# A change to a kernel

A Trainium2 kernel in Tile. Each change is traced through the code before it is run; then its result is given, and at the end why.

## The inputs

From the reference program:

~~~python
D_MODEL = 1024
BATCH = 1
SEQ = 2048
DEPTH = 1
DEC_BATCH = 8
DEC_SEQ = 4
PAST_LEN = 16384
PAGE_SIZE = 128
D_POOL = D_MODEL // 4
POOL_WINDOWS = (2, 4, 8, 16)
N_POOL_GROUPS = len(POOL_WINDOWS)
POOL_GW = D_POOL // N_POOL_GROUPS
POOL_CTX = max(POOL_WINDOWS) - 1
D_RNN = D_MODEL // 2
RG_BLOCKS = 8
RG_BW = D_RNN // RG_BLOCKS
RNN_CONV = 4
RG_C = 8.0
XA_HEADS = 4
XA_HEAD_DIM = 64
D_XA = XA_HEADS * XA_HEAD_DIM
D_MIX = D_POOL + D_RNN + D_XA
D_IN = D_POOL + 2 * D_RNN + D_XA
N_MEM = 256
D_FF = 3 * D_MODEL
FFN_CONV = 3
EPS = 1e-6
kernel_name = "hybrid_pool_rglru_xattn_convffn_step"
~~~

The reference program's inputs, by name, type and shape:

~~~text
x_prompt: float32 [1, 2048, 1024]
x_sample: float32 [8, 4, 1024]
mem_prompt: float32 [1, 256, 1024]
state_pool: float32 [1, 8, 15, 256]
state_rnn_conv: float32 [1, 8, 3, 512]
state_rnn_h: float32 [1, 8, 512]
state_ffn_conv: float32 [1, 8, 2, 3072]
cache_mem_k: float32 [1, 8, 256, 4, 64]
cache_mem_v: float32 [1, 8, 256, 4, 64]
g_mix_norm: float32 [1, 1024]
w_in: float32 [1, 1024, 1536]
w_pool: float32 [1, 4, 64, 64]
pool_scale: float32 [1, 256]
rnn_conv_w: float32 [1, 4, 512]
rnn_conv_b: float32 [1, 512]
w_rg_a: float32 [1, 8, 64, 64]
b_rg_a: float32 [1, 512]
w_rg_x: float32 [1, 8, 64, 64]
b_rg_x: float32 [1, 512]
rg_lambda: float32 [1, 512]
g_mem_norm: float32 [1, 1024]
w_mem_k: float32 [1, 1024, 256]
w_mem_v: float32 [1, 1024, 256]
g_mix_out: float32 [1, 1024]
w_out: float32 [1, 1024, 1024]
g_ffn_norm: float32 [1, 1024]
w_ff_gate: float32 [1, 1024, 3072]
w_ff_up: float32 [1, 1024, 3072]
ffn_conv_w: float32 [1, 3, 3072]
ffn_conv_b: float32 [1, 3072]
w_ff_down: float32 [1, 3072, 1024]
g_final: float32 [1024]
~~~

## The kernel

This version passes the check below.

~~~python
from contextlib import ExitStack
import concourse.bass as bass
import concourse.tile as tile
from concourse import mybir
from concourse.masks import make_identity
from concourse._compat import with_exitstack
F32 = mybir.dt.float32
F32R = mybir.dt.float32r
I32 = mybir.dt.int32
AF = mybir.ActivationFunctionType
ALU = mybir.AluOpType
AX = mybir.AxisListType
P = 128
KD = 8
EPS = 1e-6
SEQ = 2048
NB = 8
NT = 4
ND = NB * NT
NMEM = 256
NF = 24
NCOL = [344, 344, 348, 348, 348, 348]
TOK = [(86, 4)] * 2 + [(116, 3)] * 4
COFF = [0, 344, 688, 1036, 1384, 1732]
NS = 6
NBLK = 3
WMAX = 348
PC = {}
_o = 0
for _n, _w in (("g_mix", 8), ("g_ffn", 8), ("g_fin", 8), ("g_mem", 8), ("g_out", 8), ("pscale", 2),
               ("rcw", 16), ("rcb", 4), ("ba", 4), ("bx", 4), ("lam", 4), ("fcw", 72), ("fcb", 24)):
    PC[_n] = _o
    _o += _w
NPC = _o
@with_exitstack
def hybrid_kernel(ctx: ExitStack, tc: tile.TileContext, I, O):
    nc = tc.nc
    V = nc.vector
    S = nc.scalar
    G = nc.gpsimd
    T = nc.tensor
    cp = ctx.enter_context(tc.tile_pool(name="cp", bufs=1))
    wp = ctx.enter_context(tc.tile_pool(name="wp", bufs=1, reuse_waits="tile"))
    dr = ctx.enter_context(tc.tile_pool(name="dr", bufs=1, space=bass.MemoryType.DRAM))
    ctx.enter_context(tc.manual_schedule(engines={mybir.EngineType.SP}))
    class Weave:
        def __init__(self):
            self.t = 0.0
            self.bg = []
        def add(self, gen, delay=0.0):
            self.bg.append([self.t + delay, gen])
        def tick(self, dt):
            self.t += dt
            for it in list(self.bg):
                if it[0] <= self.t:
                    self.step(it)
                    break
        def step(self, it):
            try:
                cost, wait = next(it[1])
                self.t += cost
                it[0] = self.t + wait
            except StopIteration:
                self.bg.remove(it)
        def drain(self):
            while self.bg:
                it = min(self.bg, key=lambda z: z[0])
                self.t = max(self.t, it[0])
                self.step(it)
    pv = cp.tile([P, NPC], F32, name="pv")
    S.dma_start(out=pv, in_=I["pv"])
    ident = cp.tile([P, P], F32, name="ident")
    make_identity(nc, ident)
    ones = cp.tile([P, 3], F32, name="ones")
    V.memset(ones[:, 0:1], 1.0 / 1024)
    V.memset(ones[:, 1:2], 1.0 / 512)
    V.memset(ones[:, 2:3], 1.0 / 256)
    bd_src = I["bd"].rearrange("p (c j) -> p c j", c=10)
    halo = cp.tile([P, NF, 2], F32, name="halo")
    def pcol(name, j):
        return pv[:, PC[name] + j:PC[name] + j + 1]
    lam = pv[:, PC["lam"]:PC["lam"] + 4]
    sp = cp.tile([P, 6, 4], F32, name="sp")
    nl, ab, yy, zz, z2, pp = (sp[:, i, :] for i in range(6))
    V.tensor_scalar(out=nl, in0=lam, scalar1=-1.0, scalar2=None, op0=ALU.mult)
    V.tensor_tensor(out=ab, in0=lam, in1=nl, op=ALU.max)
    S.activation(out=yy, in_=ab, func=AF.Exp, scale=-1.0)
    V.tensor_scalar(out=zz, in0=yy, scalar1=2.0, scalar2=None, op0=ALU.add)
    V.reciprocal(out=zz, in_=zz)
    V.tensor_tensor(out=zz, in0=zz, in1=yy, op=ALU.mult)
    V.tensor_tensor(out=z2, in0=zz, in1=zz, op=ALU.mult)
    V.tensor_scalar(out=pp, in0=z2, scalar1=1.0 / 17, scalar2=None, op0=ALU.mult)
    for c in (15, 13, 11, 9, 7, 5, 3):
        V.scalar_tensor_tensor(out=pp, in0=pp, scalar=1.0 / c, in1=z2, op0=ALU.add, op1=ALU.mult)
    V.scalar_tensor_tensor(out=pp, in0=pp, scalar=1.0, in1=zz, op0=ALU.add, op1=ALU.mult)
    V.tensor_scalar(out=nl, in0=nl, scalar1=0.0, scalar2=8.0, op0=ALU.max, op1=ALU.mult)
    sc8 = cp.tile([P, 4], F32, name="sc8")
    V.scalar_tensor_tensor(out=sc8, in0=pp, scalar=16.0, in1=nl, op0=ALU.mult, op1=ALU.add)
    def split(hi, lo, src):
        S.activation(out=hi, in_=src, func=AF.Copy)
        V.tensor_tensor(out=lo, in0=src, in1=hi.bitcast(F32), op=ALU.subtract)
    def load_w(src, name):
        st = wp.tile([P, 1024], F32, tag="stg", bufs=3, name="st_" + name)
        nc.sync.dma_start(out=st, in_=src)
        hi = wp.tile([P, 1024], F32R, tag="w", bufs=16, name="h_" + name)
        lo = wp.tile([P, 1024], F32R, tag="w", bufs=16, name="l_" + name)
        split(hi, lo, st)
        return hi, lo
    def rsqrt(rs, v, th):
        V.tensor_scalar(out=rs.bitcast(I32), in0=v.bitcast(I32), scalar1=-0.5, scalar2=1597463007.0,
                        op0=ALU.mult, op1=ALU.add)
        for _ in range(3):
            V.scalar_tensor_tensor(out=th, in0=rs, scalar=-0.5, in1=rs, op0=ALU.mult, op1=ALU.mult)
            V.tensor_tensor(out=th, in0=th, in1=v, op=ALU.mult)
            V.scalar_tensor_tensor(out=rs, in0=th, scalar=1.5, in1=rs, op0=ALU.add, op1=ALU.mult)
    def rms_stat(sq_list, one, tj, J, st, rs, name):
        m = len(sq_list) * J
        for h, L in enumerate(sq_list):
            for j in range(J):
                for i, q in enumerate(L):
                    T.matmul(st[:tj, 400 + h * J + j:401 + h * J + j], q[:, j * tj:(j + 1) * tj],
                             ones[:, one:one + 1], start=(i == 0), stop=(i == len(L) - 1))
        vv = cp.tile([P, 8], F32, tag="vv", bufs=2, name="vv" + name)
        th = cp.tile([P, 8], F32, tag="th", bufs=2, name="th" + name)
        V.tensor_scalar(out=vv[:tj, :m], in0=st[:tj, 400:400 + m], scalar1=EPS, scalar2=None, op0=ALU.add)
        rsqrt(rs[:tj, :m], vv[:tj, :m], th[:tj, :m])
    def rms_bcast(rs, H, n, tj, J, st, out):
        for h in range(H):
            for j in range(J):
                T.transpose(st[:, h, j * tj:(j + 1) * tj],
                            rs[:tj, h * J + j:h * J + j + 1].to_broadcast([tj, P]), ident[:tj, :tj])
        S.activation(out=out, in_=st[:, 0:H, 0:n], func=AF.Copy)
    def rms(sq_list, one, n, tj, J, st, out, name):
        rs = cp.tile([P, 8], F32, tag="rs", bufs=2, name="rs" + name)
        rms_stat(sq_list, one, tj, J, st[:, 0, :], rs, name)
        rms_bcast(rs, len(sq_list), n, tj, J, st, out)
    def mix_tile(b, grp):
        return dr.tile([P, 4, 2, NCOL[2 * b]], F32, name=f"mix{grp}{b}")
    mix_r = [mix_tile(b, "r") for b in range(NBLK)]
    mix_p = [mix_tile(b, "p") for b in range(NBLK)]
    xs = I["x"]
    def x_src(s):
        return xs[:, COFF[s] * 8:(COFF[s] + NCOL[s]) * 8].rearrange("p (k t) -> p k t", k=8)
    ps_cm = tc.tile_pool(name="ps", bufs=1, space=bass.MemoryType.PSUM, reuse_waits="tile")
    ps = ps_cm.__enter__()
    xp_cm = tc.tile_pool(name="xp", bufs=1, reuse_waits="tile")
    xp = xp_cm.__enter__()
    rsx = cp.tile([P, NS, 4], F32, name="rsx")
    XT = {}
    def psA(name):
        return ps.tile([P, 2, 512], F32, tag="A", bufs=2, name=name)
    def psC(name):
        return ps.tile([P, 512], F32, tag="C", bufs=4, name=name)
    def prep(src, n, g, name, parts=2):
        x = xp.tile([P, 8, n], F32, tag="x", bufs=1, name="x" + name)
        hi = xp.tile([P, 8, n], F32R, tag="xh", bufs=2, name="xh" + name)
        lo = xp.tile([P, 8, n], F32R, tag="xl", bufs=2, name="xl" + name)
        w = KD // parts
        for h in range(parts):
            nc.sync.dma_start(out=x[:, w * h:w * h + w, :], in_=src[:, w * h:w * h + w, :])
            for k in range(w * h, w * h + w):
                S.activation(out=hi[:, k, :], in_=x[:, k, :], func=AF.Copy, scale=pcol(g, k))
                V.scalar_tensor_tensor(out=lo[:, k, :], in0=x[:, k, :], scalar=pcol(g, k), in1=hi[:, k, :].bitcast(F32),
                                       op0=ALU.mult, op1=ALU.subtract)
        return x, hi, lo
    def proj2(w0, w1, x, n, name, wv):
        pt = psA(name)
        for j, (wh, wl) in enumerate((w0, w1)):
            for k in range(KD):
                ks = slice(k * P, (k + 1) * P)
                T.matmul(pt[:, j, 0:n], wh[:, ks], x[1][:, k, :], start=(k == 0), stop=False)
                T.matmul(pt[:, j, 0:n], wh[:, ks], x[2][:, k, :], start=False, stop=False)
                T.matmul(pt[:, j, 0:n], wl[:, ks], x[1][:, k, :], start=False, stop=(k == KD - 1))
                wv.tick(0.45)
        return pt
    def bcn(rb, p0, n):
        return rb[:, None, p0:n].to_broadcast([P, 2, n - p0])
    def g_stat(sq_list, one, tj, J, rs, name):
        rms_stat([sq_list], one, tj, J, psC("st" + name), rs, name)
        yield 0.11 * J * len(sq_list), 4.0
    def g_bcast(rs, n, tj, J, rb, name):
        st = psC("bc" + name)
        for j in range(J):
            T.transpose(st[:, j * tj:(j + 1) * tj], rs[:tj, j:j + 1].to_broadcast([tj, P]), ident[:tj, :tj])
        S.activation(out=rb, in_=st[:, 0:n], func=AF.Copy)
        yield 0.1 * J, 1.0
    def g_mix(o, nch, sqn, one, s, dst, g0, name):
        n = NCOL[s]
        tj, J = TOK[s]
        S.activation(out=sqn, in_=o, func=AF.Square)
        w = nch
        while w > 1:
            w //= 2
            G.tensor_tensor(out=sqn[:, 0:w, :], in0=sqn[:, 0:w, :], in1=sqn[:, w:2 * w, :], op=ALU.add)
        yield 0.0, 2.0 + 1.2 * nch
        rs = cp.tile([P, 8], F32, tag="rs", bufs=2, name="rs" + name)
        yield from g_stat([sqn[:, 0, :]], one, tj, J, rs, name)
        rb = xp.tile([P, n], F32, tag="rb2", bufs=1, name="rb" + name)
        yield from g_bcast(rs, n, tj, J, rb, name)
        for c in range(nch):
            V.scalar_tensor_tensor(out=o[:, c, :], in0=o[:, c, :], scalar=pcol("g_out", g0 + c), in1=rb,
                                   op0=ALU.mult, op1=ALU.mult)
        G.dma_start(out=dst, in_=o)
    with tc.tile_pool(name="rp", bufs=1, reuse_waits="tile") as rp, \
            tc.manual_schedule(engines={mybir.EngineType.PE}):
        wv = Weave()
        def tmp(name, shape):
            return rp.tile(shape, F32, tag="tmp", bufs=6, name=name)
        def squares(x, n, name):
            l = []
            for h in range(2):
                sq = rp.tile([P, 4, n], F32, tag="sq", bufs=2, name=f"sq{h}{name}")
                S.activation(out=sq, in_=x[:, 4 * h:4 * h + 4, :], func=AF.Square)
                G.tensor_tensor(out=sq[:, 0:2, :], in0=sq[:, 0:2, :], in1=sq[:, 2:4, :], op=ALU.add)
                G.tensor_tensor(out=sq[:, 0, :], in0=sq[:, 0, :], in1=sq[:, 1, :], op=ALU.add)
                l.append(sq[:, 0, :])
            return l
        def new_rb(name):
            return xp.tile([P, WMAX], F32, tag="rb", bufs=2, name="rb" + name)
        RB = {}
        def g_norm(x, s, name):
            n = NCOL[s]
            tj, J = TOK[s]
            l = squares(x, n, name)
            yield 0.0, 10.0
            yield from g_stat(l, 0, tj, J, rsx[:, s, :], name)
            RB[s] = new_rb(name)
            yield from g_bcast(rsx[:, s, :], n, tj, J, RB[s][:, 0:n], name)
        wkv = []
        msrc = I["mem"].rearrange("p (k t) -> p k t", k=8)
        mx = prep(msrc, NMEM, "g_mem", "m", 4)
        for i in range(4):
            wkv.append(load_w(I["wkv"][:, i * 1024:(i + 1) * 1024], f"wkv{i}"))
        rsm = cp.tile([P, 2], F32, name="rsm")
        msq = squares(mx[0], NMEM, "m")
        xq = {0: prep(x_src(0), NCOL[0], "g_mix", "r0")}
        wr = [load_w(I["w_in"][2 + c], f"wr{c}") for c in range(2)]
        wv.add(g_norm(xq[0][0], 0, "r0"), 13.0)
        pt = psA("pkv")
        for k in range(KD):
            wh, wl = wkv[k // 2]
            ks = slice((k % 2) * 512, (k % 2) * 512 + 512)
            for mc in range(2):
                ms = slice(mc * P, (mc + 1) * P)
                T.matmul(pt[:, mc, :], mx[1][:, k, ms], wh[:, ks], start=(k == 0), stop=False)
                T.matmul(pt[:, mc, :], mx[1][:, k, ms], wl[:, ks], start=False, stop=False)
                T.matmul(pt[:, mc, :], mx[2][:, k, ms], wh[:, ks], start=False, stop=(k == KD - 1))
            wv.tick(1.3)
        kv = xp.tile([P, 2, 512], F32, name="kv")
        kT = xp.tile([P, 2, NMEM], F32, name="kT")
        def g_kv(pt):
            yield from g_stat(msq, 0, 128, 2, rsm, "m")
            for mc in range(2):
                S.activation(out=kv[:, mc, :], in_=pt[:, mc, :], func=AF.Copy, scale=rsm[:, mc:mc + 1])
            G.dma_start(out=O["kv"], in_=kv.rearrange("p c f -> p (c f)"))
            yield 0.0, 5.0
            for pr in range(2):
                pk = psC(f"pkT{pr}")
                for mc in range(2):
                    T.transpose(pk[:, mc * P:(mc + 1) * P], kv[:, mc, pr * P:(pr + 1) * P], ident)
                S.activation(out=kT[:, pr, :], in_=pk[:, 0:NMEM], func=AF.Copy)
            yield 0.5, 0.0
        wv.add(g_kv(pt))
        bdg = rp.tile([P, 8, P], F32, name="bdg")
        S.dma_start(out=bdg, in_=bd_src[:, 2:10, :])
        h_prev = rp.tile([P, 4], F32, name="hcar")
        V.memset(h_prev, 0.0)
        h0 = rp.tile([P, 4, NB], F32, name="h0")
        S.dma_start(out=h0, in_=I["h0"].rearrange("p (c b) -> p c b", c=4))
        xrd = rp.tile([P, 4, NB, 7], F32, name="xrd")
        S.dma_start(out=xrd, in_=I["conv"].rearrange("p (c b t) -> p c b t", c=4, b=NB))
        wr += [load_w(I["w_in"][2 + c], f"wr{c}") for c in range(2, 8)]
        xr_prev = {}
        def t0(z):
            return z[:, :, 0:ND].rearrange("p c (b t) -> p c b t", t=NT)[:, :, :, 0]
        def g_gates(s, c2, n, st):
            xc, r, ii = st["xc"], st["r"], st["i"]
            dec = s == 0
            for c in (2 * c2, 2 * c2 + 1):
                for d, (dst, bias) in enumerate(((r, "ba"), (ii, "bx"))):
                    pg = psC(f"pg{s}{c}{d}")
                    T.matmul(pg[:, 0:n], bdg[:, 4 * d + c, :], xc[:, c, :], start=True, stop=True)
                    S.activation(out=dst[:, c, :], in_=pg[:, 0:n], func=AF.Sigmoid, bias=pcol(bias, c))
                V.tensor_scalar(out=r[:, c, :], in0=r[:, c, :], scalar1=sc8[:, c:c + 1], scalar2=None, op0=ALU.mult)
                yield 1.2, 2.0
            if c2 == 1:
                th, a = st["th"], st["a"] = tmp(f"th{s}", [P, 4, n]), tmp(f"a{s}", [P, 4, n])
                S.activation(out=th, in_=r, func=AF.Tanh)
                S.activation(out=a, in_=r, func=AF.Exp, scale=-1.0)
                S.activation(out=r, in_=a, func=AF.Square)
                V.scalar_tensor_tensor(out=th, in0=r, scalar=1.0, in1=th, op0=ALU.add, op1=ALU.mult)
                S.activation(out=th, in_=th, func=AF.Sqrt)
                G.tensor_tensor(out=ii, in0=ii, in1=xc, op=ALU.mult)
                V.tensor_tensor(out=ii, in0=ii, in1=th, op=ALU.mult)
                if dec:
                    d0 = rp.tile([P, 4, NB], F32, name="d0")
                    V.tensor_tensor(out=d0, in0=t0(a), in1=h0, op=ALU.mult)
                    V.tensor_tensor(out=t0(ii), in0=t0(ii), in1=d0, op=ALU.add)
                    V.memset(t0(a), 0.0)
        for s in range(NS):
            n = NCOL[s]
            dec = s == 0
            p0 = ND if dec else 0
            npr = n - p0
            b, hb = divmod(s, 2)
            x = xq.pop(s)
            if s + 1 < NS:
                xq[s + 1] = prep(x_src(s + 1), NCOL[s + 1], "g_mix", f"r{s + 1}")
                if s:
                    wv.add(g_norm(xq[s + 1][0], s + 1, f"r{s + 1}"), 3.0)
            st = {k: tmp(f"{k}{s}", [P, 4, n]) for k in ("xc", "r", "i")}
            xc = st["xc"]
            for c2 in range(2):
                pt = proj2(wr[2 * c2], wr[2 * c2 + 1], x, n, f"pr{s}{c2}", wv)
                if s == 0 and c2 == 0:
                    while s not in RB:
                        wv.tick(0.5)
                    wv.add(g_norm(xq[1][0], 1, "r1"), 3.0)
                rb = RB[s]
                xr = rp.tile([P, 2, 3 + WMAX], F32, tag="xr", bufs=3, name=f"xr{s}{c2}")
                if dec:
                    V.memset(xr[:, :, 0:3], 0.0)
                else:
                    V.tensor_copy(xr[:, :, 0:3], xr_prev[c2])
                V.tensor_tensor(out=xr[:, :, 3:3 + npr], in0=pt[:, :, p0:n], in1=bcn(rb, p0, n), op=ALU.mult)
                if dec:
                    for j in range(2):
                        V.tensor_tensor(out=xrd[:, 2 * c2 + j, :, 3:7],
                                        in0=pt[:, j, 0:ND].rearrange("p (b t) -> p b t", t=NT),
                                        in1=rb[:, 0:ND].rearrange("p (b t) -> p b t", t=NT), op=ALU.mult)
                xr_prev[c2] = xr[:, :, npr:npr + 3]
                for j in range(2):
                    c = 2 * c2 + j
                    V.tensor_scalar(out=xc[:, c, p0:n], in0=xr[:, j, 3:3 + npr], scalar1=pcol("rcw", 4 * c + 3),
                                    scalar2=pcol("rcb", c), op0=ALU.mult, op1=ALU.add)
                    for i in range(3):
                        V.scalar_tensor_tensor(out=xc[:, c, p0:n], in0=xr[:, j, i:i + npr],
                                               scalar=pcol("rcw", 4 * c + i), in1=xc[:, c, p0:n],
                                               op0=ALU.mult, op1=ALU.add)
                    if dec:
                        xcd = xc[:, c, 0:ND].rearrange("p (b t) -> p b t", t=NT)
                        V.tensor_scalar(out=xcd, in0=xrd[:, c, :, 3:7], scalar1=pcol("rcw", 4 * c + 3),
                                        scalar2=pcol("rcb", c), op0=ALU.mult, op1=ALU.add)
                        for i in range(3):
                            V.scalar_tensor_tensor(out=xcd, in0=xrd[:, c, :, i:i + NT],
                                                   scalar=pcol("rcw", 4 * c + i), in1=xcd,
                                                   op0=ALU.mult, op1=ALU.add)
                wv.add(g_gates(s, c2, n, st), 4.0)
            g = tmp(f"g{s}", [P, 4, n])
            for c2 in range(2):
                pt = proj2(wr[4 + 2 * c2], wr[5 + 2 * c2], x, n, f"pq{s}{c2}", wv)
                V.tensor_tensor(out=g[:, 2 * c2:2 * c2 + 2, :], in0=pt[:, :, 0:n], in1=bcn(rb, 0, n), op=ALU.mult)
            while "a" not in st:
                wv.tick(0.5)
            S.activation(out=g, in_=g, func=AF.Gelu_apprx_tanh)
            a, ii = st["a"], st["i"]
            for c in range(4):
                V.tensor_tensor_scan(out=xc[:, c, p0:n], data0=a[:, c, p0:n], data1=ii[:, c, p0:n],
                                     initial=h_prev[:, c:c + 1], op0=ALU.mult, op1=ALU.add)
                if dec:
                    V.tensor_tensor_scan(out=xc[:, c, 0:ND], data0=a[:, c, 0:ND], data1=ii[:, c, 0:ND],
                                         initial=0.0, op0=ALU.mult, op1=ALU.add)
            V.tensor_copy(h_prev, xc[:, :, n - 1])
            if dec:
                hs = rp.tile([P, 4, NB], F32, name="hs")
                V.tensor_copy(hs, xc[:, :, 0:ND].rearrange("p c (b t) -> p c b t", t=NT)[:, :, :, NT - 1])
                G.dma_start(out=O["h_s"], in_=hs.rearrange("p c b -> p (c b)"))
                G.dma_start(out=O["conv_s"], in_=xrd.rearrange("p c b t -> p (c b t)"))
            if s == NS - 1:
                cpo = rp.tile([P, 4, 3], F32, name="cpo")
                for c2 in range(2):
                    V.tensor_copy(cpo[:, 2 * c2:2 * c2 + 2, :], xr_prev[c2])
                G.dma_start(out=O["h_p"], in_=h_prev)
                G.dma_start(out=O["conv_p"], in_=cpo.rearrange("p c t -> p (c t)"))
            V.tensor_tensor(out=g, in0=g, in1=xc, op=ALU.mult)
            wv.add(g_mix(g, 4, st["th"], 1, s, mix_r[b][:, :, hb, :], 2, f"o{s}"), 8.0)
        wv.drain()
    with tc.tile_pool(name="pp", bufs=1, reuse_waits="tile") as rp, \
            tc.manual_schedule(engines={mybir.EngineType.PE}):
        wv = Weave()
        def tmp(name, shape):
            return rp.tile(shape, F32, tag="tmp", bufs=2, name=name)
        wq = [load_w(I["w_in"][c], f"wq{c}") for c in (10, 11)]
        xq = {0: prep(x_src(0), NCOL[0], "g_mix", "p0")}
        wq += [load_w(I["w_in"][c], f"wq{c}") for c in (0, 1)]
        def cache(nm):
            l = []
            for i in range(4):
                t = wp.tile([P, 2, 2, NMEM], F32, tag="w", bufs=16, name=f"{nm}{i}")
                nc.sync.dma_start(out=t, in_=I[nm][:, i * 1024:(i + 1) * 1024].rearrange(
                    "p (b c m) -> p b c m", b=2, c=2))
                l.append(t)
            return l
        lo_, hi_ = slice(0, 64), slice(64, 128)
        def half(h):
            return slice(64 * (h % 2), 64 * (h % 2) + 64)
        def g_pool(s, n, npr, p0, df):
            b, hb = divmod(s, 2)
            op = rp.tile([P, 2, n], F32, tag="ox", bufs=3, name=f"op{s}")
            for ch in range(2):
                pP = psC(f"pP{s}{ch}")
                T.matmul(pP[:, 0:n], bdp[:, ch, :], df[:, ch, :], start=True, stop=True)
                S.activation(out=op[:, ch, :], in_=pP[:, 0:n], func=AF.Copy, scale=pcol("pscale", ch))
                yield 0.6, 0.0
            yield from g_mix(op, 2, tmp(f"sqp{s}", [P, 2, n]), 2, s, mix_p[b][:, 0:2, hb, :], 0, f"p{s}")
        def softmax(sv, e, m4, w, nh):
            for v, i in sv:
                V.tensor_reduce(out=m4[:w, i:i + v.shape[1]], in_=v, op=ALU.max, axis=AX.X)
            V.tensor_scalar(out=m4[:w, 0:nh], in0=m4[:w, 0:nh], scalar1=-0.125, scalar2=None, op0=ALU.mult)
            for v, i in sv:
                for h in range(v.shape[1]):
                    S.activation(out=e[:w, i + h, :], in_=v[:, h, :], func=AF.Exp, bias=m4[:w, i + h:i + h + 1],
                                 scale=0.125, accum_out=m4[:w, 4 + i + h:5 + i + h])
            V.reciprocal(out=m4[:w, 8:8 + nh], in_=m4[:w, 4:4 + nh])
            for h in range(nh):
                V.tensor_scalar(out=e[:w, h, :], in0=e[:w, h, :], scalar1=m4[:w, 8 + h:9 + h], scalar2=None,
                                op0=ALU.mult)
        def g_attn(s, n, npr, p0, q):
            b, hb = divmod(s, 2)
            PT = rp.tile([P, 2, 4, WMAX], F32, tag="PT", bufs=1, name=f"PT{s}")
            ox = rp.tile([P, 2, n], F32, tag="ox", bufs=3, name=f"ox{s}")
            aw = 104 if p0 else 116
            es = {}
            def score(j):
                c0 = j * aw
                w = min(aw, npr - c0)
                sv = []
                for hh in range(2):
                    pS = psC(f"pS{s}{j}{hh}").rearrange("p (c m) -> p c m", c=2)
                    for c in range(2):
                        T.matmul(pS[:w, c, :], q[half(hh), c, p0 + c0:p0 + c0 + w], kT[half(hh), c, :],
                                 start=True, stop=True)
                    sv.append((pS[:w], 2 * hh))
                e = rp.tile([P, 4, NMEM], F32, tag="e", bufs=2, name=f"e{s}{j}")
                m4 = rp.tile([P, 12], F32, tag="m4", bufs=3, name=f"m4{s}{j}")
                softmax(sv, e, m4, w, 4)
                es[j] = (e, c0, w)
            def transp(j):
                e, c0, w = es[j]
                for mc in range(2):
                    pT = psC(f"pT{s}{j}{mc}")
                    for h in range(4):
                        T.transpose(pT[:, h * w:(h + 1) * w], e[:w, h, mc * P:(mc + 1) * P], ident[:w, :w])
                    V.tensor_copy(PT[:, mc, :, c0:c0 + w], pT[:, 0:4 * w].rearrange("p (h t) -> p h t", h=4))
            score(0)
            yield 1.5, 0.0
            score(1)
            yield 1.5, 5.5
            transp(0)
            yield 0.9, 0.0
            score(2)
            yield 1.5, 1.0
            transp(1)
            yield 0.9, 5.5
            transp(2)
            yield 0.9, 1.5
            for c in range(2):
                pV = psC(f"pV{s}{c}")
                for mc in range(2):
                    for hh in range(2):
                        T.matmul(pV[half(hh), 0:npr], kv[:, mc, 256 + c * P + hh * 64:320 + c * P + hh * 64],
                                 PT[:, mc, 2 * hh + c, 0:npr], start=(mc == 0), stop=(mc == 1))
                S.activation(out=ox[:, c, p0:n], in_=pV[:, 0:npr], func=AF.Copy)
                yield 2.2, 0.0
            if p0:
                yield from g_dec(q, ox)
            yield from g_mix(ox, 2, tmp(f"sqx{s}", [P, 2, n]), 2, s, mix_p[b][:, 2:4, hb, :], 6, f"x{s}")
        def g_dec(q, ox):
            qd = q[:, :, 0:ND].rearrange("p c (b t) -> p c b t", t=NT)
            qf = []
            for hb2 in range(2):
                qz = tmp(f"qz{hb2}", [P, 4 * 272 + 64])
                G.memset(qz, 0.0)
                qv = qz[:, 64 * hb2:64 * hb2 + 1088].rearrange("p (b c m) -> p b c m", b=4, c=2)
                for hh in range(2):
                    for c in range(2):
                        V.tensor_copy(qv[half(hh), :, c, 4 * hh:4 * hh + 4], qd[half(hh), c, 4 * hb2:4 * hb2 + 4])
                qf.append(qz)
            yield 0.0, 4.0
            pS = psC("pSd")
            for i in range(2 * NB):
                T.matmul(pS[:, 0:NMEM], qf[i // 8][:, (i % 8) * P:(i % 8 + 1) * P], kc[i // 4][:, i // 2 % 2, i % 2, :],
                         start=(i == 0), stop=(i == 2 * NB - 1))
            e = rp.tile([P, 4, NMEM], F32, tag="e", bufs=2, name="ed")
            m4 = rp.tile([P, 12], F32, tag="m4", bufs=3, name="m4d")
            softmax([(pS[:, None, 0:NMEM], 0)], e, m4, P, 1)
            yield 6.5, 3.5
            pT = psC("pTd")
            for mc in range(2):
                T.transpose(pT[:, mc * P:(mc + 1) * P], e[:, 0, mc * P:(mc + 1) * P], ident)
            V.tensor_copy(e[:, 1, :], pT[:, 0:NMEM])
            yield 0.2, 1.5
            pV = psC("pVd")
            for bb in range(NB):
                for c in range(2):
                    for mc in range(2):
                        T.matmul(pV[:, (c * NB + bb) * 8:(c * NB + bb) * 8 + 8],
                                 vc[bb // 2][:, bb % 2, mc, c * P:(c + 1) * P],
                                 e[:, 1, mc * P + bb * 16 + c * 8:mc * P + bb * 16 + c * 8 + 8],
                                 start=(mc == 0), stop=(mc == 1))
            pvv = pV[:, 0:16 * NB].rearrange("p (c b h t) -> p c b h t", c=2, b=NB, h=2)
            for hh in range(2):
                for c in range(2):
                    V.tensor_copy(ox[half(hh), c, 0:ND].rearrange("p (b t) -> p b t", t=NT), pvv[half(hh), c, :, hh, :])
            yield 2.0, 0.0
        u_prev = None
        for s in range(NS):
            n = NCOL[s]
            tj, J = TOK[s]
            dec = s == 0
            p0 = ND if dec else 0
            npr = n - p0
            rb = new_rb(f"p{s}")
            for _ in g_bcast(rsx[:, s, :], n, tj, J, rb[:, 0:n], f"p{s}"):
                pass
            if s + 1 < NS:
                xq[s + 1] = prep(x_src(s + 1), NCOL[s + 1], "g_mix", f"p{s + 1}")
            x = xq.pop(s)
            q = rp.tile([P, 2, WMAX], F32, tag="q", bufs=2, name=f"q{s}")
            pt = proj2(wq[0], wq[1], x, n, f"pq{s}", wv)
            V.tensor_tensor(out=q[:, :, 0:n], in0=pt[:, :, 0:n], in1=bcn(rb, 0, n), op=ALU.mult)
            if dec:
                kc, vc = cache("kc"), cache("vc")
            wv.add(g_attn(s, n, npr, p0, q), 1.8)
            u = rp.tile([P, 2, 15 + WMAX], F32, tag="u", bufs=2, name=f"u{s}")
            if s == 0:
                V.memset(u[:, :, 0:15], 0.0)
            else:
                V.tensor_copy(u[:, :, 0:15], u_prev)
            u_prev = u[:, :, npr:npr + 15]
            pt = proj2(wq[2], wq[3], x, n, f"pu{s}", wv)
            V.tensor_tensor(out=u[:, :, 15:15 + npr], in0=pt[:, :, p0:n], in1=bcn(rb, p0, n), op=ALU.mult)
            wa = rp.tile([P, 2, 15 + WMAX], F32, tag="wa", bufs=1, name=f"wa{s}")
            wb = rp.tile([P, 2, 15 + WMAX], F32, tag="wb", bufs=1, name=f"wb{s}")
            df = rp.tile([P, 2, n], F32, tag="df", bufs=1, name=f"df{s}")
            if s == 0:
                invw = rp.tile([P, 2], F32, name="invw")
                for ch in range(2):
                    for hf in range(2):
                        V.memset(invw[64 * hf:64 * hf + 64, ch:ch + 1], 1.0 / (2 << (2 * ch + hf)))
                icnt = rp.tile([P, 2, 15], F32, name="icnt")
                S.dma_start(out=icnt, in_=I["icnt"].rearrange("p (c t) -> p c t", c=2))
                upd = rp.tile([P, 2, NB, 19], F32, name="upd")
                S.dma_start(out=upd, in_=I["pool"].rearrange("p (c b t) -> p c b t", c=2, b=NB))
                bdp = rp.tile([P, 2, P], F32, name="bdp")
                S.dma_start(out=bdp, in_=bd_src[:, 0:2, :])
            e_ = 15 + npr
            G.tensor_tensor(out=wa[:, :, 1:e_], in0=u[:, :, 1:e_], in1=u[:, :, 0:e_ - 1], op=ALU.add)
            G.tensor_tensor(out=wb[:, 1, 3:e_], in0=wa[:, 1, 3:e_], in1=wa[:, 1, 1:e_ - 2], op=ALU.add)
            G.tensor_tensor(out=wb[hi_, 0, 3:e_], in0=wa[hi_, 0, 3:e_], in1=wa[hi_, 0, 1:e_ - 2], op=ALU.add)
            G.tensor_tensor(out=wa[:, 1, 7:e_], in0=wb[:, 1, 7:e_], in1=wb[:, 1, 3:e_ - 4], op=ALU.add)
            G.tensor_tensor(out=wb[hi_, 1, 15:e_], in0=wa[hi_, 1, 15:e_], in1=wa[hi_, 1, 7:e_ - 8], op=ALU.add)
            for ch in range(2):
                for sl, ww in ((lo_, wa), (hi_, wb)):
                    V.scalar_tensor_tensor(out=df[sl, ch, p0:n], in0=ww[sl, ch, 15:e_], scalar=invw[sl, ch:ch + 1],
                                           in1=u[sl, ch, 15:e_], op0=ALU.mult, op1=ALU.subtract)
                    if s == 0:
                        V.tensor_tensor(out=ww[sl, ch, 15:30], in0=ww[sl, ch, 15:30], in1=icnt[sl, ch, :], op=ALU.mult)
                        V.tensor_tensor(out=df[sl, ch, p0:p0 + 15], in0=ww[sl, ch, 15:30], in1=u[sl, ch, 15:30],
                                        op=ALU.subtract)
            if dec:
                for ch in range(2):
                    V.tensor_tensor(out=upd[:, ch, :, 15:19], in0=pt[:, ch, 0:ND].rearrange("p (b t) -> p b t", t=NT),
                                    in1=rb[:, 0:ND].rearrange("p (b t) -> p b t", t=NT), op=ALU.mult)
                wc = rp.tile([P, 2, NB, 19], F32, tag="wa", bufs=1, name="wc")
                wd = rp.tile([P, 2, NB, 19], F32, tag="wb", bufs=1, name="wd")
                G.tensor_tensor(out=wc[:, :, :, 1:19], in0=upd[:, :, :, 1:19], in1=upd[:, :, :, 0:18], op=ALU.add)
                G.tensor_tensor(out=wd[:, 1, :, 3:19], in0=wc[:, 1, :, 3:19], in1=wc[:, 1, :, 1:17], op=ALU.add)
                G.tensor_tensor(out=wd[hi_, 0, :, 3:19], in0=wc[hi_, 0, :, 3:19], in1=wc[hi_, 0, :, 1:17], op=ALU.add)
                G.tensor_tensor(out=wc[:, 1, :, 7:19], in0=wd[:, 1, :, 7:19], in1=wd[:, 1, :, 3:15], op=ALU.add)
                G.tensor_tensor(out=wd[hi_, 1, :, 15:19], in0=wc[hi_, 1, :, 15:19], in1=wc[hi_, 1, :, 7:11], op=ALU.add)
                for ch in range(2):
                    for sl, ww in ((lo_, wc), (hi_, wd)):
                        V.scalar_tensor_tensor(out=df[sl, ch, 0:ND].rearrange("p (b t) -> p b t", t=NT),
                                               in0=ww[sl, ch, :, 15:19], scalar=invw[sl, ch:ch + 1],
                                               in1=upd[sl, ch, :, 15:19], op0=ALU.mult, op1=ALU.subtract)
                G.dma_start(out=O["pool_s"], in_=upd.rearrange("p c b t -> p (c b t)"))
            if s == NS - 1:
                upo = rp.tile([P, 2, 15], F32, name="upo")
                V.tensor_copy(upo, u_prev)
                G.dma_start(out=O["pool_p"], in_=upo.rearrange("p c t -> p (c t)"))
            wv.add(g_pool(s, n, npr, p0, df), 9.0)
        wv.drain()
    xp_cm.__exit__(None, None, None)
    ps_cm.__exit__(None, None, None)
    with tc.tile_pool(name="fp", bufs=1, reuse_waits="tile") as fp, \
            tc.tile_pool(name="psf", bufs=2, space=bass.MemoryType.PSUM, reuse_waits="tile") as psf:
        def psA(name):
            return psf.tile([P, 2, 512], F32, tag="A", name=name)
        def psB(name):
            return psf.tile([P, 2, 512], F32, tag="B", name=name)
        def act_pair(name, n):
            hi = fp.tile([P, 8, 2, n], F32R, tag="ah", bufs=1, name="h" + name)
            lo = fp.tile([P, 8, 2, n], F32R, tag="al", bufs=1, name="l" + name)
            return hi, lo
        def small(tag, bufs, n, name, dt=F32):
            return fp.tile([P, 2, n], dt, tag=tag, bufs=bufs, name=name)
        def acc3(pt, w, ks, a, n, k, nk):
            for i, (w_, a_) in enumerate(((w[0], a[0]), (w[0], a[1]), (w[1], a[0]))):
                for h in range(2):
                    T.matmul(pt[:, h, 0:n], w_[:, ks], a_[h], start=(k == 0 and i == 0), stop=(k == nk - 1 and i == 2))
        def ks_(k):
            return slice(k * P, (k + 1) * P)
        def square_sum(d, y, ss, n, name):
            if d == 0:
                S.activation(out=ss, in_=y[:, d], func=AF.Square)
                return None
            sq = small("xn", 2, n, f"sqf{name}{d}")
            S.activation(out=sq, in_=y[:, d], func=AF.Square)
            if d < KD - 1:
                G.tensor_tensor(out=ss, in0=ss, in1=sq, op=ALU.add)
            return sq
        def norm(ss, sq, n, tj, J, name):
            rb = small("rbf", 1, n, "rbf" + name)
            rms([[ss[:, h, :], sq[:, h, :]] for h in range(2)], 0, n, tj, J, psB("sf" + name), rb, "f" + name)
            return rb
        def make_down(f, w, hp, y, n, tj, J, b):
            last_f = f == NF - 1
            ss = small("ssum", 2, n, f"sn{b}") if last_f else None
            steps = []
            keep = {}
            def step(d):
                pt = psB(f"pd{b}_{f}_{d}")
                acc3(pt, w, ks_(d), [[z[:, h, :] for h in range(2)] for z in hp], n, 0, 1)
                V.tensor_tensor(out=y[:, d], in0=pt[:, :, 0:n], in1=y[:, d], op=ALU.add)
                if last_f:
                    keep["sq"] = square_sum(d, y, ss, n, f"n{b}")
                    S.activation(out=y[:, d], in_=y[:, d], func=AF.Copy, scale=pcol("g_fin", d))
            def fin():
                rb = norm(ss, keep["sq"], n, tj, J, f"n{b}")
                for k in range(KD):
                    eng = V if b == NBLK - 1 and k % 4 != 3 else G
                    eng.tensor_tensor(out=y[:, k], in0=y[:, k], in1=rb, op=ALU.mult)
                    o0 = COFF[2 * b] * 8 + k * 2 * n
                    (nc.sync if b == NBLK - 1 else G).dma_start(out=O["y"][:, o0:o0 + 2 * n],
                                                               in_=y[:, k].rearrange("p h t -> p (h t)"))
            for d in range(KD):
                steps.append(lambda d=d: step(d))
            if last_f:
                steps.append(fin)
            return steps
        down_q = []
        for b in range(NBLK):
            n = NCOL[2 * b]
            tj, J = TOK[2 * b]
            dec = b == 0
            p0 = ND if dec else 0
            nn = 2 * n
            npr = nn - p0
            mix = act_pair(f"m{b}", n)
            y = fp.tile([P, 8, 2, n], F32, tag="y", bufs=2, name=f"y{b}")
            wo = [load_w(I["w_out"][0], f"wo{b}0")]
            for k in range(KD):
                st = wp.tile([P, 2, n], F32, tag="stg", bufs=3, name=f"sm{b}{k}")
                src = mix_r[b][:, k - 2] if 2 <= k < 6 else mix_p[b][:, k if k < 2 else k - 4]
                nc.sync.dma_start(out=st, in_=src)
                split(mix[0][:, k], mix[1][:, k], st)
            wo.append(load_w(I["w_out"][1], f"wo{b}1"))
            for h in range(2):
                nc.sync.dma_start(out=y[:, :, h, :], in_=x_src(2 * b + h))
            if b == 0:
                dctx = fp.tile([P, NF, NB, 6], F32, name="dctx")
                nc.sync.dma_start(out=dctx, in_=I["ffn"].rearrange("p (f b t) -> p f b t", f=NF, b=NB))
            ssum = small("ssum", 2, n, f"ss{b}")
            for d in range(KD):
                if d > 1:
                    wo.append(load_w(I["w_out"][d], f"wo{b}{d}"))
                pt = psA(f"po{b}{d}")
                for k in range(KD):
                    acc3(pt, wo[d], ks_(k), [[z[:, k, h, :] for h in range(2)] for z in mix], n, k, KD)
                V.tensor_tensor(out=y[:, d], in0=pt[:, :, 0:n], in1=y[:, d], op=ALU.add)
                sq = square_sum(d, y, ssum, n, f"a{b}")
            act = act_pair(f"a{b}", n)
            rb = norm(ssum, sq, n, tj, J, f"a{b}")
            for k in range(KD):
                t = small("xn", 2, n, f"xn{b}{k}")
                V.scalar_tensor_tensor(out=t, in0=y[:, k], scalar=pcol("g_ffn", k), in1=rb, op0=ALU.mult, op1=ALU.mult)
                split(act[0][:, k], act[1][:, k], t)
            av = [[[z[:, k, h, :] for h in range(2)] for z in act] for k in range(KD)]
            while down_q:
                down_q.pop(0)()
            for f in range(NF):
                wg = load_w(I["w_gate"][f], f"wg{b}_{f}")
                wu = load_w(I["w_up"][f], f"wu{b}_{f}")
                wd = load_w(I["w_down"][f], f"wd{b}_{f}")
                fill = f < NF - 1 or b == NBLK - 1
                gt = fp.tile([P, 2 + nn], F32, tag="gt", bufs=1, name=f"gt{b}_{f}")
                if not dec:
                    G.tensor_copy(gt[:, 0:2], halo[:, f, :])
                pg = psA(f"pg{b}_{f}")
                for k in range(KD):
                    acc3(pg, wg, ks_(k), av[k], n, k, KD)
                    if fill and k in (3, 5, 7) and down_q:
                        down_q.pop(0)()
                S.activation(out=gt[:, 2:2 + nn].rearrange("p (h t) -> p h t", h=2), in_=pg[:, :, 0:n], func=AF.Copy)
                G.tensor_copy(halo[:, f, :], gt[:, nn:nn + 2])
                cv = fp.tile([P, nn], F32, tag="cv", bufs=1, name=f"cv{b}_{f}")
                V.tensor_scalar(out=cv, in0=gt[:, 2:2 + nn], scalar1=pcol("fcw", 3 * f + 2), scalar2=None, op0=ALU.mult)
                for i in range(2):
                    c0 = p0 + 2 - i if dec else 0
                    V.scalar_tensor_tensor(out=cv[:, c0:nn], in0=gt[:, c0 + i:nn + i], scalar=pcol("fcw", 3 * f + i),
                                           in1=cv[:, c0:nn], op0=ALU.mult, op1=ALU.add)
                if dec:
                    G.tensor_copy(dctx[:, f, :, 2:6], gt[:, 2:2 + ND].rearrange("p (b t) -> p b t", t=NT))
                    cvd = cv[:, 0:ND].rearrange("p (b t) -> p b t", t=NT)
                    for i in range(2):
                        V.scalar_tensor_tensor(out=cvd, in0=dctx[:, f, :, i:i + NT], scalar=pcol("fcw", 3 * f + i),
                                               in1=cvd, op0=ALU.mult, op1=ALU.add)
                S.activation(out=cv, in_=cv, func=AF.Gelu_apprx_tanh, bias=pcol("fcb", f))
                pu = psA(f"pu{b}_{f}")
                for k in range(KD):
                    acc3(pu, wu, ks_(k), av[k], n, k, KD)
                    if fill and k in (0, 1, 3, 5, 7) and down_q:
                        down_q.pop(0)()
                while fill and down_q:
                    down_q.pop(0)()
                hp = (small("hh", 2, n, f"hh{b}_{f}", F32R), small("hl", 2, n, f"hl{b}_{f}", F32R))
                cv2 = cv.rearrange("p (h t) -> p h t", h=2)
                V.tensor_tensor(out=cv2, in0=pu[:, :, 0:n], in1=cv2, op=ALU.mult)
                split(hp[0], hp[1], cv2)
                down_q += make_down(f, wd, hp, y, n, tj, J, b)
            if dec:
                G.dma_start(out=O["ffn_s"], in_=dctx.rearrange("p f b t -> p (f b t)"))
        G.dma_start(out=O["ffn_p"], in_=halo.rearrange("p f t -> p (f t)"))
        while down_q:
            down_q.pop(0)()
_OUTS = {"y": 2080 * 8, "pool_p": 30, "conv_p": 12, "h_p": 4, "ffn_p": 48, "kv": 1024,
         "pool_s": 2 * NB * 19, "conv_s": 4 * NB * 7, "h_s": 4 * NB, "ffn_s": NF * NB * 6}
def _chunks(w):
    k, n = w.shape
    return w.reshape(k // P, P, n // P, P).transpose(2, 1, 0, 3).reshape(n // P, P, k)
def _pack(inp):
    import numpy as np
    f = {k: np.asarray(v) for k, v in inp.items()}
    d = {}
    xT = np.concatenate([f["x_sample"].reshape(ND, -1), f["x_prompt"].reshape(SEQ, -1)], axis=0).T
    d["x"] = np.concatenate([xT[:, o:o + n].reshape(8, P, n).transpose(1, 0, 2).reshape(P, 8 * n)
                             for o, n in zip(COFF, NCOL)], axis=1)
    d["mem"] = f["mem_prompt"].reshape(NMEM, -1).T.reshape(8, P, NMEM).transpose(1, 0, 2).reshape(P, 8 * NMEM)
    d["w_in"] = _chunks(f["w_in"][0])
    d["w_out"] = _chunks(f["w_out"][0])
    d["w_gate"] = _chunks(f["w_ff_gate"][0])
    d["w_up"] = _chunks(f["w_ff_up"][0])
    d["w_down"] = f["w_ff_down"][0].reshape(NF, P, 1024)
    wkv = np.concatenate([f["w_mem_k"][0], f["w_mem_v"][0]], axis=1)
    d["wkv"] = wkv.reshape(8, P, 512).transpose(1, 0, 2).reshape(P, 4096)
    def cols(v):
        return v.reshape(-1, P).T
    def cols_t(w):
        t, c = w.shape
        return w.reshape(t, c // P, P).transpose(2, 1, 0).reshape(P, -1)
    d["pv"] = np.concatenate([
        cols(f["g_mix_norm"]), cols(f["g_ffn_norm"]), cols(f["g_final"]), cols(f["g_mem_norm"]), cols(f["g_mix_out"]),
        cols(f["pool_scale"]), cols_t(f["rnn_conv_w"][0]), cols(f["rnn_conv_b"]), cols(f["b_rg_a"]), cols(f["b_rg_x"]),
        cols(f["rg_lambda"]), cols_t(f["ffn_conv_w"][0]), cols(f["ffn_conv_b"])], axis=1)
    bd = np.zeros((P, 10, P), f["w_pool"].dtype)
    for base, w in ((0, f["w_pool"][0]), (2, f["w_rg_a"][0]), (6, f["w_rg_x"][0])):
        for i in range(w.shape[0]):
            o = 64 * (i % 2)
            bd[o:o + 64, base + i // 2, o:o + 64] = w[i]
    d["bd"] = bd.reshape(P, 10 * P)
    def ctx_t(s, t):
        b, t0, c = s.shape
        z = np.zeros((P, c // P, b, t0 + t), s.dtype)
        z[..., :t0] = s.reshape(b, t0, c // P, P).transpose(3, 2, 0, 1)
        return z.reshape(P, -1)
    d["pool"] = ctx_t(f["state_pool"][0], NT)
    d["conv"] = ctx_t(f["state_rnn_conv"][0], NT)
    d["ffn"] = ctx_t(f["state_ffn_conv"][0], NT)
    d["h0"] = f["state_rnn_h"][0].reshape(NB, 4, P).transpose(2, 1, 0).reshape(P, -1)
    d["kc"] = f["cache_mem_k"][0].transpose(0, 2, 3, 1).reshape(NB, 2, P, NMEM).transpose(2, 0, 1, 3).reshape(P, -1)
    d["vc"] = f["cache_mem_v"][0].reshape(NB, 2, P, 256).transpose(2, 0, 1, 3).reshape(P, -1)
    ic = np.zeros((P, 2, 15), np.float32)
    for ch in range(2):
        for hf in range(2):
            for t in range(15):
                ic[64 * hf:64 * hf + 64, ch, t] = 1.0 / min(t + 1, 2 << (2 * ch + hf))
    d["icnt"] = ic.reshape(P, 30)
    return {k: np.ascontiguousarray(v) for k, v in d.items()}
def kernel(**inputs):
    import numpy as np
    import concourse.bacc as _bacc
    from concourse.bass_utils import run_bass_kernel_spmd as _run
    nc = _bacc.Bacc("TRN2", target_bir_lowering=False, num_devices=1)
    arrays, I, O = {}, {}, {}
    for k, a in _pack(inputs).items():
        arrays[f"in_{k}_dram"] = a
        I[k] = nc.dram_tensor(f"in_{k}_dram", a.shape, mybir.dt.from_np(a.dtype), kind="ExternalInput").ap()
    for k, w in _OUTS.items():
        O[k] = nc.dram_tensor(f"out_{k}_dram", (P, w), F32, kind="ExternalOutput").ap()
    with tile.TileContext(nc) as tc:
        hybrid_kernel(tc, I, O)
    r = _run(nc, [arrays], core_ids=[0])
    o = {k: np.asarray(r.results[0][f"out_{k}_dram"]) for k in _OUTS}
    yT = np.empty((1024, 2080), np.float32)
    for b in range(NBLK):
        n = NCOL[2 * b]
        c0 = COFF[2 * b]
        blk = o["y"][:, c0 * 8:(c0 + 2 * n) * 8].reshape(P, 8, 2 * n)
        yT[:, c0:c0 + 2 * n] = blk.transpose(1, 0, 2).reshape(1024, 2 * n)
    y = np.ascontiguousarray(yT.T)
    def back(a, c, rest):
        a = a.reshape((P, c) + rest)
        a = np.moveaxis(a, (0, 1), (-1, -2))
        return np.ascontiguousarray(a.reshape(a.shape[:-2] + (c * P,)))
    kv = o["kv"].reshape(P, 2, 512).transpose(1, 0, 2).reshape(NMEM, 512)
    pool_s = back(o["pool_s"], 2, (NB, 19))[:, 4:]
    conv_s = back(o["conv_s"], 4, (NB, 7))[:, 4:]
    ffn_s = back(o["ffn_s"], NF, (NB, 6))[:, 4:]
    return (y[ND:].reshape(1, SEQ, 1024), y[:ND].reshape(NB, NT, 1024),
            back(o["pool_p"], 2, (15,))[None, None], back(o["conv_p"], 4, (3,))[None, None],
            back(o["h_p"], 4, ())[None, None], back(o["ffn_p"], NF, (2,))[None, None],
            np.ascontiguousarray(kv[:, :256]).reshape(1, 1, NMEM, 4, 64),
            np.ascontiguousarray(kv[:, 256:]).reshape(1, 1, NMEM, 4, 64),
            np.ascontiguousarray(pool_s)[None], np.ascontiguousarray(conv_s)[None],
            back(o["h_s"], 4, (NB,))[None], np.ascontiguousarray(ffn_s)[None])
~~~

## The check

Each version is built for the chip and then run in the instruction-level simulator with its race detector on. The run must end, and the outputs must be finite and agree with the reference within bounds. A version can fail by a data race, a semaphore race, a deadlock, NaN or inf, wrong values, a read of memory that it has not written, or a refusal by the build. The simulator fills memory that was never written with NaN and refuses most reads of bytes that still belong to an earlier tile. Tile gives a tile its slot at its first write; tiles of one tag take their slots in the order in which the code first writes them, while other ready work may be reordered; a deadlock over slots is found when the kernel is built.

## Change 1, to the kernel above

~~~diff
--- before.py
+++ after.py
@@ -43,6 +43,7 @@
     wp = ctx.enter_context(tc.tile_pool(name="wp", bufs=1, reuse_waits="tile"))
     dr = ctx.enter_context(tc.tile_pool(name="dr", bufs=1, space=bass.MemoryType.DRAM))
     ctx.enter_context(tc.manual_schedule(engines={mybir.EngineType.SP}))
+    GD, AD = 7.0, 7.5
     class Weave:
         def __init__(self):
             self.t = 0.0
@@ -52,16 +53,24 @@
         def tick(self, dt):
             self.t += dt
             for it in list(self.bg):
-                if it[0] <= self.t:
-                    self.step(it)
+                if it[0] <= self.t and it in self.bg:
+                    if self.step(it):
+                        break
+        def finish(self, gen):
+            for it in self.bg:
+                if it[1] is gen:
+                    while it in self.bg:
+                        self.step(it)
                     break
         def step(self, it):
             try:
                 cost, wait = next(it[1])
                 self.t += cost
                 it[0] = self.t + wait
+                return cost > 0
             except StopIteration:
                 self.bg.remove(it)
+                return False
         def drain(self):
             while self.bg:
                 it = min(self.bg, key=lambda z: z[0])
@@ -151,18 +160,24 @@
         return ps.tile([P, 2, 512], F32, tag="A", bufs=2, name=name)
     def psC(name):
         return ps.tile([P, 512], F32, tag="C", bufs=4, name=name)
-    def prep(src, n, g, name, parts=2):
+    def g_prep(st, src, n, g, name, parts=2, wait=1.2):
         x = xp.tile([P, 8, n], F32, tag="x", bufs=1, name="x" + name)
         hi = xp.tile([P, 8, n], F32R, tag="xh", bufs=2, name="xh" + name)
         lo = xp.tile([P, 8, n], F32R, tag="xl", bufs=2, name="xl" + name)
+        st += [x, hi, lo]
         w = KD // parts
         for h in range(parts):
             nc.sync.dma_start(out=x[:, w * h:w * h + w, :], in_=src[:, w * h:w * h + w, :])
-            for k in range(w * h, w * h + w):
-                S.activation(out=hi[:, k, :], in_=x[:, k, :], func=AF.Copy, scale=pcol(g, k))
-                V.scalar_tensor_tensor(out=lo[:, k, :], in0=x[:, k, :], scalar=pcol(g, k), in1=hi[:, k, :].bitcast(F32),
-                                       op0=ALU.mult, op1=ALU.subtract)
-        return x, hi, lo
+        for k in range(KD):
+            S.activation(out=hi[:, k, :], in_=x[:, k, :], func=AF.Copy, scale=pcol(g, k))
+            V.scalar_tensor_tensor(out=lo[:, k, :], in0=x[:, k, :], scalar=pcol(g, k), in1=hi[:, k, :].bitcast(F32),
+                                   op0=ALU.mult, op1=ALU.subtract)
+            yield 0.0, wait
+    def prep(*args):
+        st = []
+        for _ in g_prep(st, *args):
+            pass
+        return st
     def proj2(w0, w1, x, n, name, wv):
         pt = psA(name)
         for j, (wh, wl) in enumerate((w0, w1)):
@@ -204,6 +219,7 @@
     with tc.tile_pool(name="rp", bufs=1, reuse_waits="tile") as rp, \
             tc.manual_schedule(engines={mybir.EngineType.PE}):
         wv = Weave()
+        pg_ = None
         def tmp(name, shape):
             return rp.tile(shape, F32, tag="tmp", bufs=6, name=name)
         def squares(x, n, name):
@@ -304,8 +320,12 @@
             npr = n - p0
             b, hb = divmod(s, 2)
             x = xq.pop(s)
+            wv.finish(pg_)
             if s + 1 < NS:
-                xq[s + 1] = prep(x_src(s + 1), NCOL[s + 1], "g_mix", f"r{s + 1}")
+                xq[s + 1] = []
+                pg_ = g_prep(xq[s + 1], x_src(s + 1), NCOL[s + 1], "g_mix", f"r{s + 1}", 2, 2.0)
+                wv.add(pg_)
+                wv.tick(0.0)
                 if s:
                     wv.add(g_norm(xq[s + 1][0], s + 1, f"r{s + 1}"), 3.0)
             st = {k: tmp(f"{k}{s}", [P, 4, n]) for k in ("xc", "r", "i")}
@@ -345,7 +365,7 @@
                             V.scalar_tensor_tensor(out=xcd, in0=xrd[:, c, :, i:i + NT],
                                                    scalar=pcol("rcw", 4 * c + i), in1=xcd,
                                                    op0=ALU.mult, op1=ALU.add)
-                wv.add(g_gates(s, c2, n, st), 4.0)
+                wv.add(g_gates(s, c2, n, st), GD)
             g = tmp(f"g{s}", [P, 4, n])
             for c2 in range(2):
                 pt = proj2(wr[4 + 2 * c2], wr[5 + 2 * c2], x, n, f"pq{s}{c2}", wv)
@@ -378,6 +398,7 @@
     with tc.tile_pool(name="pp", bufs=1, reuse_waits="tile") as rp, \
             tc.manual_schedule(engines={mybir.EngineType.PE}):
         wv = Weave()
+        pg_ = None
         def tmp(name, shape):
             return rp.tile(shape, F32, tag="tmp", bufs=2, name=name)
         wq = [load_w(I["w_in"][c], f"wq{c}") for c in (10, 11)]
@@ -445,13 +466,13 @@
             score(0)
             yield 1.5, 0.0
             score(1)
-            yield 1.5, 5.5
+            yield 1.5, AD
             transp(0)
             yield 0.9, 0.0
             score(2)
             yield 1.5, 1.0
             transp(1)
-            yield 0.9, 5.5
+            yield 0.9, AD
             transp(2)
             yield 0.9, 1.5
             for c in range(2):
@@ -510,11 +531,14 @@
             dec = s == 0
             p0 = ND if dec else 0
             npr = n - p0
+            wv.finish(pg_)
             rb = new_rb(f"p{s}")
             for _ in g_bcast(rsx[:, s, :], n, tj, J, rb[:, 0:n], f"p{s}"):
                 pass
             if s + 1 < NS:
-                xq[s + 1] = prep(x_src(s + 1), NCOL[s + 1], "g_mix", f"p{s + 1}")
+                xq[s + 1] = []
+                pg_ = g_prep(xq[s + 1], x_src(s + 1), NCOL[s + 1], "g_mix", f"p{s + 1}", 2, 1.5)
+                wv.add(pg_)
             x = xq.pop(s)
             q = rp.tile([P, 2, WMAX], F32, tag="q", bufs=2, name=f"q{s}")
             pt = proj2(wq[0], wq[1], x, n, f"pq{s}", wv)
~~~

### Trace

1. Hunks in order.
 - `GD, AD = 7.0, 7.5`: constants for trace-time delays.
 - `tick`: several zero-cost steps may now run in one tick. `finish` runs one generator to its end, and `step` returns `cost > 0`.
 - `prep` becomes the generator `g_prep`. It touches tags `x` (1), `xh` (2), `xl` (2), SP DMAs, and ACT and DVE splits.
 - First phase: `finish(pg_)`, list `xq[s+1]`, `tick(0.0)`, `xq[s+1][0]`.
 - `g_gates` delay 4.0 becomes GD; tag `tmp` (6), PSUM tag `C`.
 - Second phase: `pg_ = None`, AD in `g_attn`, `finish`, background prep; tags `e`, `PT`, `tmp`, `C`.

2. Does the new `tick` step a removed item? It walks `list(self.bg)` and tests `it in self.bg`. `finish` breaks straight after its inner loop, so changing the list there is harmless. `finish(None)` matches no generator, and a finished `pg_` is absent from `bg`. Both names are set before use.

3. Are the splits complete before the matmuls read them? `x = xq.pop(s)` takes the same list object that `st += [x, hi, lo]` filled. `wv.finish(pg_)` then runs the remaining k up to 7 before `proj2` reads `x[1][:, k, :]`. In the second phase `finish` precedes the pop. The direct `prep(msrc, NMEM, "g_mem", "m", 4)` exhausts the generator; w=2 and four DMAs cover k=0..7. Every slice is written first.

4. Both DMAs of x are traced in the first step. A `squares(x)` run between later steps therefore reads wholly loaded data.

5. Is `xq[s+1]` empty at `xq[s+1][0]`? A costly step could break `tick(0.0)` before g_prep. Trip s=0: the kv loop gives t=10.4, and bg is norm0 (13.0), kv (10.4), prep1 (10.4). kv steps first at cost 0.44 and breaks. The index is not taken here for s=0, since `if s` guards it. prep1 takes its first step at 11.29 inside proj2, and `xq[1][0]` is read only after the RB loop. That closes s=0.

6. Trip s=1: norm0's broadcast is near 28.5 and norm1 is added at about 32. It steps at 32, 42, 47 and about 49.8. Gates c2=0 start near 36 and gates c2=1 near 44, ending about 51.5. The fourth projection ends near 56.6, and mix0 is ready only 8 later. At `tick(0.0)` bg is mix0 (64.6) and prep2 (56.6), so prep2 steps and the list has three entries.

7. Middle trips last about 36 units: 28.8 of ticks and about 7 of costs. Norm needs 17 to 20 from its start at +3. The mix of the previous trip ends near +21, and the gates are forced out by `while "a" not in st`. Only the new mix, 8 away, is left ahead of prep. At s=4 the same holds; at s=5 there is no prep. `rb = RB[s]` is filled one trip earlier. The question of an IndexError ends negative.

8. Slot `x` (1): x r1's DMA is traced at 11.29, and squares of x r0 at 13.09. Does SP waiting on the slot block them? The squares are ACT work needing `sq` slots, which are freed by the memory stat that PE has at t=10.4, before anything that reads x r1. ACT is outside manual scheduling, so it reaches them. Later trips trace squares before the next load. `xh`/`xl` (2): the slot for s+1 waits for s-1's matmuls, already earlier on PE.

9. `tmp` (6) in phase one with GD=7: trip s+1 writes xc, r, i into slots freed by xc, r, i, a of s. th and g of s are freed by mix(s), whose PE steps are traced by about +20. The first write of g(s+1) is past +21.6 and has a fourth slot anyway. th and a come at about +27. No PE instruction waits on a later one.

10. Phase two is tighter. Trip 0 from t=0, rounding aside: attn0 is due at 9.0; score0 9.0, score1 10.95 (then 19.95), transp0 20.1, score2 21.45, transp1 24.3 (then 32.7), pool0 26.55 with its mix square at 28.65. attn1 starts about 30.9, then attn0 transp2 32.85, pool0 stat 34.2, attn1 score1 35.09, attn0 pV 37.04 and 39.69, g_dec's qz 42.34. So attn1 overlaps attn0.

11. `PT` (1): PT1 is first written after attn1's transp0, at about 44.1, after both pV of attn0. `e` (2): e10 takes e01's slot, freed by transp1 at 24.3. e11 takes e02's, freed by transp2 at 32.85, before score1 at 35.09.

12. Could ed wait on a transpose behind pTd? attn1's transp0 is at 44.09 and score2 at 45.44, then pSd at 47.39, transp1 at 54.34, pTd at about 57.5. e12 takes e10's slot. ed takes e11's, freed by a transpose ahead of pTd. If rounding moves attn1 one tick, pTd still stands 10 units after pSd (6.5 cost + 3.5 wait), and ready transposes go first.

13. `tmp` (2): qz0 and qz1 need sqp0 released. Its stat (34.2) is on PE before pSd. sqx0 is at 62 and sqx1 near 72, after pSd; sqx0's stat is at about 68.3, ahead of sqp1 near 74. `ox` (3): the order is op0, ox0, op1, ox1; ox1 reuses op0, finished at 44. `rb2` (1) waits only on DVE multiplies.

14. PSUM `C` (4): at most two score tiles wait for an `e` slot while two remain for the transposes that free it. These are whole-bank tiles, and the Trainium skill's PSUM page gives 8 banks: 4 for `A`, 4 for `C`, unchanged. No two live tiles share a bank.

15. SP order in trip 0 of phase two: p1's loads are traced at the first tick, before the caches. x p0 needs only its splits, and `w` holds 8 + 8 = 16. Later trips have no SP load that must precede prep's.

16. Operands, dtypes and arithmetic of every moved instruction are the same. Space does not grow. The riskiest accesses are `xq[s+1][0]` after `tick(0.0)`, closed by the 8.0 delay of the only remaining item, and ed's slot, closed by attn1's transpose ahead of pTd. The forecast is a pass, with residual doubt in trace-time interleavings.

Verdict before the run: it passes the check (chance of passing: 86 in 100).

### Result

The version passed the check.

## Why change 1 passed

A near version read memory that it had not written, or went out of bounds:

~~~text
RuntimeError: Attempt to read data for sbuf tensor xhp3_3244 (id: 265) accessed memory that's potentially conflicting with
  - xhp1_2549 (line 163, id: 204)
~~~

From that version to this one:

~~~diff
--- before.py
+++ after.py
@@ -54,7 +54,7 @@
             self.t += dt
             for it in list(self.bg):
-                if it[0] <= self.t:
-                    self.step(it)
-                    break
+                if it[0] <= self.t and it in self.bg:
+                    if self.step(it):
+                        break
         def finish(self, gen):
             for it in self.bg:
@@ -68,6 +68,8 @@
                 self.t += cost
                 it[0] = self.t + wait
+                return cost > 0
             except StopIteration:
                 self.bg.remove(it)
+                return False
         def drain(self):
             while self.bg:
@@ -218,4 +220,5 @@
             tc.manual_schedule(engines={mybir.EngineType.PE}):
         wv = Weave()
+        pg_ = None
         def tmp(name, shape):
             return rp.tile(shape, F32, tag="tmp", bufs=6, name=name)
@@ -318,7 +321,9 @@
             b, hb = divmod(s, 2)
             x = xq.pop(s)
+            wv.finish(pg_)
             if s + 1 < NS:
                 xq[s + 1] = []
-                wv.add(g_prep(xq[s + 1], x_src(s + 1), NCOL[s + 1], "g_mix", f"r{s + 1}", 2, 2.0))
+                pg_ = g_prep(xq[s + 1], x_src(s + 1), NCOL[s + 1], "g_mix", f"r{s + 1}", 2, 2.0)
+                wv.add(pg_)
                 wv.tick(0.0)
                 if s:
@@ -394,4 +399,5 @@
             tc.manual_schedule(engines={mybir.EngineType.PE}):
         wv = Weave()
+        pg_ = None
         def tmp(name, shape):
             return rp.tile(shape, F32, tag="tmp", bufs=2, name=name)
@@ -526,4 +532,5 @@
             p0 = ND if dec else 0
             npr = n - p0
+            wv.finish(pg_)
             rb = new_rb(f"p{s}")
             for _ in g_bcast(rsx[:, s, :], n, tj, J, rb[:, 0:n], f"p{s}"):
@@ -531,5 +538,6 @@
             if s + 1 < NS:
                 xq[s + 1] = []
-                wv.add(g_prep(xq[s + 1], x_src(s + 1), NCOL[s + 1], "g_mix", f"p{s + 1}", 2, 1.5))
+                pg_ = g_prep(xq[s + 1], x_src(s + 1), NCOL[s + 1], "g_mix", f"p{s + 1}", 2, 1.5)
+                wv.add(pg_)
             x = xq.pop(s)
             q = rp.tile([P, 2, WMAX], F32, tag="q", bufs=2, name=f"q{s}")
~~~

The easiest place to break is the background split. `g_prep` writes one slice `hi[:, k, :]` and one slice `lo[:, k, :]` per step, while `proj2` reads all eight. A weave that lags leaves the last slices unwritten when the matmuls are traced. In the passing version `wv.finish(pg_)` runs the generator to its end before `proj2(wq[0], wq[1], x, n, f"pq{s}", wv)`. The new `tick` also lets a zero-cost split step share a tick with other due items.

The near version had neither. Each tick stepped the first due item and broke, so a split step could lose its tick to attention or pool work, and nothing completed the generator at the next trip. Tag `xh` has two slots, so `xhp3` takes the slot of `xhp1`. The message names exactly that pair: a read of `xhp3` touched bytes still held as `xhp1`. The reader is likely a projection matmul in trip 3 of the second phase, since the message names no instruction.

The rule comes from the message and the stated check: a read must not touch bytes that still belong to an earlier tile. Tile's semaphores order recorded accesses. They cannot supply a write that is traced after its reader.

The trace in hindsight. The forecast was right. Step 3 decided it: "`finish` precedes the pop" in the second phase, and the remaining k run before `proj2` in both.

Step 6 has a false statement, "norm1 is added at about 32". Recounted, the `RB` loop ends near 28.8, so norm1 is added there and falls due near 31.8. Its first step near 32 stands, and the conclusion is unaffected.

Rounding aside, the recount of steps 10 and 12 agrees: score1 at 10.95, transp1 at 24.3, `pSd` at 47.39. Step 9's "th and a come at about +27" is about 3 early for a middle trip: `g_gates` for `c2 == 1` falls due near +23.6 and yields twice at 3.2 each, so they come near +30. The later time leaves its conclusion unaffected.

The pass settles the doubts about an empty `xq[s+1][0]` and about slot deadlocks over `e`, `tmp`, `ox` and `C` for this build. It settles nothing about the chip.

To carry over. When an eager producer becomes a generator stepped by an estimated clock, check that a line forces it to its end before the first full read, whatever the estimates say. With rotating slots, a late slice means the reader meets the earlier tile's bytes.
